# Two-layer conditioned transformer with attention, retention, Fourier mixing and gated MLP

A Trainium2 kernel in raw Bass, and a series of changes to it. Each change is traced through the code, then its result is given.

SP streams weight units into a two-half `stage` buffer, and Pool splits each 512-column slot into a high part `ring_hi` and a remainder `ring_lo` in an eight-slot ring that PE consumes with three matmuls per product. PE also builds the modulation outputs from `mod_row`, transposes the normalised heads, and runs the attention and retention matmuls in PSUM. ACT evacuates PSUM and does the transcendental work, while DVE does norms, rotary embedding and residuals. Each engine has its own instruction stream, and counting semaphores order them. The helper `need` adds the increments of earlier layers (`signals`) to a wait's own count, and `link` and `done` make DVE wait on its own steps.

## The inputs

The reference program's inputs, by name, type and shape:

~~~text
x: float32 [1, 512, 1024]
c: float32 [1, 1024]
ctx: float32 [1, 256, 1024]
c_ctx: float32 [1024]
w_mod: float32 [2, 1024, 6144]
b_mod: float32 [2, 6144]
w_in: float32 [2, 1024, 2304]
a_q_norm: float32 [2, 64]
a_k_norm: float32 [2, 64]
b_sink: float32 [2, 4]
f_mix: float32 [2, 4, 64, 64]
r_decay: float32 [2, 2, 4]
r_gn_w: float32 [2, 256]
w_out: float32 [2, 1024, 1024]
ln1_w: float32 [2, 1024]
ln1_b: float32 [2, 1024]
w_gate_up: float32 [2, 1024, 5632]
w_down: float32 [2, 2816, 1024]
ln2_w: float32 [2, 1024]
ln2_b: float32 [2, 1024]
~~~

## The kernel

This version passes the check below. Parts that the changes do not touch are left out, as marked.

~~~python
from contextlib import ExitStack
import numpy as np
import concourse.bass as bass
from concourse import mybir
ALU = mybir.AluOpType
ACT = mybir.ActivationFunctionType
F32 = mybir.dt.float32
R32 = mybir.dt.float32r
AX = mybir.AxisListType.X
P = 128
D = 1024
DEPTH = 2
CTX, SEQ = 256, 512
TOK = CTX + SEQ
NT = TOK // P
CT = CTX // P
HD = 64
FF = 2816
FC = FF // P
HALF = FC // 2
KC = D // P
GRID_W = 64
ALPHA = (2.0 * DEPTH) ** 0.25
EPS = 1e-6
NEG = -1e30
RING = 8
LAT = list(range(CT, NT))
ALL = list(range(NT))
SEGMENTS = {"modA": [0] * 8, "win": [4] * 9, "modB": [0] * 8, "modG": [0] * 4, "wout": [4] * 4, "modC": [0] * 4,
            "gu0": [4] * HALF, "dn0": [4, 4, 3] * 2, "gu1": [4] * HALF, "dn1": [4, 4, 3] * 2}
MOD_BLOCKS = {"modA": [0, 1, 2, 3], "modB": [6, 7, 8, 9], "modG": [4, 5], "modC": [10, 11]}
# ... lines 32 to 54 left out
    def rot(pos, n):
        inv = (f(10000.0) ** (-np.arange(n, dtype=f) / f(n))).astype(f)
        ang = (pos.astype(f)[:, None] * inv[None, :]).astype(f).astype(np.float64)
        return np.cos(ang), np.sin(ang)
# ... lines 59 to 82 left out
def build(nc, x, c, ctx_in, c_ctx, w_mod, b_mod, w_in, a_q_norm, a_k_norm, b_sink, f_mix, r_decay,
# ... lines 84 to 86 left out
    with stack:
        base = (nc.sbuf_base + 63) // 64 * 64
        at = [base]
        def place(name, shape, dt=F32, offset=None):
            size = int(np.prod(shape[1:])) * 4
            if offset is None:
                offset = at[0]
                at[0] += (size + 31) // 32 * 32
            return nc.alloc_sbuf_tensor_at(name, shape, dt, offset=offset)
        X = place("resid", [P, NT, D])
# ... lines 97 to 101 left out
        PR = at[0]
        at[0] += 62720
        BR = at[0]
# ... lines 105 to 134 left out
        hid = place("hid", [P, HALF, TOK], offset=PR)
        silu_g = place("silu_g", [P, 2, TOK], offset=PR + 33792)
        hs_hi = place("hs_hi", [P, 3, TOK], R32, offset=PR + 39936)
        hs_lo = place("hs_lo", [P, 3, TOK], R32, offset=PR + 49152)
        xn = place("xn", [P, 2, D], offset=PR + 39936)
        hbuf = place("hbuf", [P, 2, D], offset=PR + 48128)
        bc = place("bc", [P, 4, D], offset=BR)
        ident = place("ident", [P, P])
        rope_seq = place("rope_seq", [P, 4, 2, HD])
        padded = place("padded", [P, 4, P], offset=at[0] - 2048)
        mask = place("mask", [P, 2, P])
        mod_row = place("mod_row", [3, 2, 512])
        qk_w = place("qk_w", [P, 2, HD])
        st = place("st", [P, NT, 34])
        c_row = place("c_row", [2 * KC, P], offset=PR)
        c_silu = place("c_silu", [P, 2, KC])
        mod_col = place("mod_col", [P, 4, KC, 2])
        ssq = place("ssq", [P, NT, 6])
        rms = place("rms", [P, NT, 6])
# ... lines 154 to 169 left out
        ps = stack.enter_context(nc.psum_tensor("ps", [P, 8, 512], F32))
        sems = {}
        def sem(*name):
            key = "_".join(str(n) for n in name)
            if key not in sems:
                sems[key] = stack.enter_context(nc.semaphore(key))
            return sems[key]
        x_in, c_in, const_in = sem("x_in"), sem("c_in"), sem("const_in")
        unit_in = [sem("unit_in", 0), sem("unit_in", 1)]
        bias_row_in = [sem("bias_row_in", 0), sem("bias_row_in", 1)]
        w_hi, w_ready, ring_used, mod_used = sem("w_hi"), sem("w_ready"), sem("ring_used"), sem("mod_used")
        mod_row_ready, mod_out, mod_out_read = sem("mod_row_ready"), sem("mod_out"), sem("mod_out_read")
        c_ready = sem("c_ready")
        N_CONST = 5
        def tiles_of(l):
            return ALL if l < DEPTH - 1 else LAT
        def block_tiles(l, b):
            return tiles_of(l) if b in (2, 4) else ALL
        def pre_count(l, b, n):
            return sum(len(block_tiles(l, a)) for a in range(b)) + n + 1
        def unit_wait(e, u):
            e.wait_ge(unit_in[u % 2], 16 * UNITS[u][4])
        def unit_release_wait(e, u):
            _, n, slots, mods, _ = UNITS[u]
            e.wait_ge(w_ready, slots) if n else e.wait_ge(mod_used, mods)
        MOD_KEYS = [(*key, i) for key in ORDER for i in range(len(MOD_BLOCKS.get(key[1], ())))]
        MOD_OUT = {}
# ... lines 197 to 202 left out
        def mod_done(l, seg):
            n, k = MOD_OUT[(l, seg, len(MOD_BLOCKS[seg]) - 1)]
            return n + k
        def acc_wait(e, l, seg, p, n, nt, last_slot):
            if n == nt - 1:
                e.wait_ge(ring_used, last_slot + 1)
            else:
                need(e, seg + "_acc", l, p * (nt - 1) + n + 1)
        def win_last_slot(l, b):
            return SLOT0[(l, "win")] + (8 * b + 7 if b < 4 else 35)
        def dn_slot(l, p, j):
            return SLOT0[(l, f"dn{p // 2}")] + (p % 2) * HALF + j
# ... lines 215 to 220 left out
        def hid_slot_wait(e, l, p, j):
            n, depth = (p % 2) * HALF + j, 3 if p < 2 else 8
            if n >= depth:
                m = n - depth
                e.wait_ge(ring_used, dn_slot(l, p - p % 2 + m // HALF, m % HALF) + 1)
            elif p >= 2:
                e.wait_ge(ring_used, SLOT0[(l, "dn1")])
        def attn_items(l):
            items = []
            for g in "AB":
                for t in tiles_of(l):
                    if t < CT:
                        keys = [0, 1]
                    elif g == "A":
                        keys = ALL
                    else:
                        keys = [0, 1] + [k for k in (t - 1, t, t + 1) if CT <= k < NT]
                    items += [(g, t, h, keys) for h in range(4)]
            return items
        def ret_items(l):
            items = []
            for h in range(4):
                items += [(h, s, True) for s in ALL]
                if l < DEPTH - 1:
                    items += [(h, s, False) for s in range(CT)]
            return items
        NORMS = [("pre", 0)] + [(l, w) for l in range(DEPTH) for w in (1, 2)]
        def signals(name, l):
            if isinstance(l, tuple):
                if l[0] == "pre":
                    return 0 if name in ("var1", "sd1", "scale1", "normed") else NT
                return len(tiles_of(l[0]))
            nt, blocks = len(tiles_of(l)), [len(block_tiles(l, b)) for b in range(5)]
            n_attn, n_ret, need_ctx = len(attn_items(l)), len(ret_items(l)), l < DEPTH - 1
            return {
                "win_acc": sum(blocks) - 5, "wout_acc": 2 * (nt - 1), "dn_acc": 4 * (nt - 1),
                "pre_ready": sum(blocks), "post_ready": sum(blocks[:4]), "qk_T": sum(blocks[:4]),
                "qk_read": sum(blocks[:4]), "ssq_ready": NT, "rms_sd": NT, "qkw_in": 32 if l == 0 else 64,
                "scores_ready": n_attn, "neg_ready": n_attn, "probs_ready": n_attn, "probs_T_done": n_attn,
                "probs_T_ready": n_attn, "probs_T2_ready": sum(len(i[3]) > 4 for i in attn_items(l)),
                "values_done": n_attn, "o_read": n_attn, "o_T": 2 * nt, "o_hi": 2 * nt, "o_T_lo": 2 * nt,
                "sink_in": 16, "lg_in": 16, "lg_exp": 1, "pad_zero": 1, "q_pad": n_attn, "k_pad": n_ret, "lg_ln": 1, "delta_in": 16,
                "ret_scores": n_ret, "decayed_ready": n_ret, "ret_values": n_ret, "o_ret_ready": 4,
                "strip_arg": 4, "strip_exp": 12, "strip_ready": 4,
                "four_in": 16 * (7 if need_ctx else 6), "gn_in": 16, "mix_zero": 1, "g_done": 1, "g_ready": 1,
                "ab_done": nt, "ab_ready": nt, "gvar": nt, "gsd": nt, "y_ret_ready": nt, "y_T": nt, "y_hi": nt,
                "y_lo": nt, "four_done": 4 if need_ctx else 2, "four_hi": 4 if need_ctx else 2,
                "four_lo": 4 if need_ctx else 2, "norm_in": 64, "silu_ready": 2 * HALF, "hid_ready": 2 * HALF,
                "hid_hi": 4 * HALF, "hid_split": 4 * HALF, "wout_read": 2 * nt, "dn_read": 4 * nt,
            }[name]
        def need(e, name, l, n):
            before = NORMS[:NORMS.index(l)] if isinstance(l, tuple) else range(l)
            e.wait_ge(sem(name), n + sum(signals(name, k) for k in before))
        block = stack.enter_context(nc.Block())
        @block.sync
        def _(sp):
            def send(u, src):
                if u >= 2:
                    unit_release_wait(sp, u - 2)
                sp.dma_start(stage[:, u % 2, 0:src[1]].rearrange(src[2], **src[3]), src[0]).then_inc(unit_in[u % 2], 16)
            def rows(w, k0, n, c0, width):
                return (w[k0 * P:(k0 + n) * P, c0:c0 + width].rearrange("(k p) c -> p k c", p=P), n * width,
                        "p (k c) -> p k c", {"k": n})
            def gu_src(l, h, f):
                return w_gate_up[l, :, h * FF:(h + 1) * FF].rearrange("(k p) c -> p k c", p=P)[:, :, bass.ds(f * P, P)]
            for l, seg in ORDER:
                u0 = UNIT0[(l, seg)]
                if seg in MOD_BLOCKS:
                    for i, b in enumerate(MOD_BLOCKS[seg]):
                        m = BLOCK0[(l, seg)] + i
                        if m >= 2:
                            sp.wait_ge(mod_out, sum(MOD_OUT[MOD_KEYS[m - 2]]))
                        sp.dma_start(mod_row[2:3, m % 2, :], b_mod[l:l + 1, b * 512:(b + 1) * 512]).then_inc(bias_row_in[m % 2], 16)
                        for h in range(2):
                            send(u0 + 2 * i + h, rows(w_mod[l], 4 * h, 4, b * 512, 512))
                elif seg == "win":
                    for b in range(4):
                        for h in range(2):
                            send(u0 + 2 * b + h, rows(w_in[l], 4 * h, 4, b * 512, 512))
                    send(u0 + 8, rows(w_in[l], 0, 8, 2048, 256))
                elif seg == "wout":
                    for i in range(4):
                        send(u0 + i, rows(w_out[l], 4 * (i % 2), 4, (i // 2) * 512, 512))
                elif seg[:2] == "gu":
                    f0 = HALF * int(seg[2])
                    dst = [stage[:, q, :].rearrange("p (k g c) -> p k g c", k=KC, g=2) for q in range(2)]
                    def send_gu(e, f):
                        for h in range(2):
                            sp.dma_start(dst[(u0 + e) % 2][:, :, h, :], gu_src(l, h, f)).then_inc(unit_in[(u0 + e) % 2], 16)
                    for g in range(2):
                        unit_release_wait(sp, u0 + g - 2)
                        send_gu(g, f0 + g)
                    with sp.Fori(1, HALF // 2) as i:
                        for e in range(2):
                            sp.wait_ge(w_ready, i * 8 + (SLOT0[(l, seg)] - 8 + 4 * (e + 1)))
                            send_gu(e, i * 2 + (f0 + e))
                    unit_release_wait(sp, u0 + HALF - 3)
                    send_gu(HALF - 1, f0 + HALF - 1)
                else:
                    f0 = HALF * int(seg[2])
                    for i in range(6):
                        k0 = f0 + 4 * (i % 3)
                        send(u0 + i, rows(w_down[l], k0, SEGMENTS[seg][i], (i // 3) * 512, 512))
            for n, t in enumerate(LAT):
                sp.wait_ge(sem("x_ready"), n + 1)
                sp.dma_start(out[0, (t - CT) * P:(t - CT + 1) * P, :], X[:, t, :]).then_inc(sem("out_sent"), 16)
            sp.wait_ge(sem("out_sent"), 16 * len(LAT))
        @block.gpsimd
        def _(pool):
            def split(g, par, j, n_hi):
                nc.gpsimd.tensor_scalar(ring_hi[:, g % RING, :], stage[:, par, j * 512:(j + 1) * 512], 1.0, 0.0,
                                        ALU.mult, ALU.add).then_inc(w_hi, 1)
                pool.wait_ge(w_hi, n_hi)
                nc.gpsimd.tensor_tensor(ring_lo[:, g % RING, :], stage[:, par, j * 512:(j + 1) * 512],
                                        ring_hi[:, g % RING, :].bitcast(F32), ALU.subtract).then_inc(w_ready, 1)
            def pads(l):
                items, rets = attn_items(l), ret_items(l)
                need(pool, "qk_read", l, sum(len(block_tiles(l, b)) for b in range(4)))
                for a in range(2):
                    other = slice((1 - a) * HD, (1 - a) * HD + HD)
                    z = nc.gpsimd.memset(padded[other, 2 * a:2 * a + 2, :], 0.0)
                z.then_inc(sem("pad_zero"), 1)
                need(pool, "pad_zero", l, 1)
                for i, (g, t, h, _) in enumerate(items):
                    rows = slice((h // 2) * HD, (h // 2) * HD + HD)
                    if i >= 4:
                        need(pool, "scores_ready", l, i - 3)
                    nc.gpsimd.tensor_scalar(padded[rows, h, :], qk_attn[g][rows, h % 2, t * P:(t + 1) * P], 1.0, 0.0,
                                            ALU.mult, ALU.add).then_inc(sem("q_pad"), 1)
                need(pool, "scores_ready", l, len(items))
                for i, (h, s, _) in enumerate(rets):
                    rows = slice((h % 2) * HD, (h % 2) * HD + HD)
                    if i >= 2:
                        need(pool, "ret_scores", l, i - 1)
                    nc.gpsimd.tensor_scalar(padded[rows, 2 * (h % 2) + i % 2, :], k_ret[rows, h // 2, s * P:(s + 1) * P],
                                            1.0, 0.0, ALU.mult, ALU.add).then_inc(sem("k_pad"), 1)
            for l, seg in ORDER:
                u0, g0 = UNIT0[(l, seg)], SLOT0[(l, seg)]
                if seg == "modB":
                    pads(l)
                if seg in MOD_BLOCKS:
                    continue
                for n in SEGMENTS[seg]:
                    unit_wait(pool, u0)
                    for j in range(n):
                        if g0 >= RING:
                            pool.wait_ge(ring_used, g0 - 7)
                        split(g0, u0 % 2, j, g0 + 1)
                        g0 += 1
                    u0 += 1
        @block.tensor
        def _(pe):
            def product(o, a_hi, a_lo, b_hi, b_lo, first, last):
                nc.tensor.matmul(o, a_hi, b_hi, start=first, stop=False)
                nc.tensor.matmul(o, a_hi, b_lo, start=False, stop=False)
                return nc.tensor.matmul(o, a_lo, b_hi, start=False, stop=last)
            def mod_segment(l, seg):
                for i, b in enumerate(MOD_BLOCKS[seg]):
# ... lines 379 to 381 left out
                    for h in range(2):
                        u = UNIT0[(l, seg)] + 2 * i + h
                        unit_wait(pe, u)
                        for k in range(4):
                            mm = nc.tensor.matmul(ps[0:2, m % 2, :], c_silu[:, :, 4 * h + k],
                                                  stage[:, u % 2, k * 512:(k + 1) * 512],
                                                  start=(4 * h + k == 0), stop=(4 * h + k == 7))
                        mm.then_inc(mod_used, 1)
                    pe.wait_ge(mod_row_ready, m + 1)
                    pe.wait_ge(bias_row_in[m % 2], 16 * (m // 2 + 1))
                    n, k = MOD_OUT[(l, seg, i)]
                    for o in range(k):
                        if n + o >= 2:
                            pe.wait_ge(mod_out_read, n + o - 1)
                        bank = 2 + (n + o) % 2
                        if seg in ("modA", "modB"):
                            for q in range(4):
                                mm = nc.tensor.matmul(ps[:, bank, 2 * q:2 * q + 2], mod_row[:, m % 2, q * P:(q + 1) * P],
                                                      sel[:, 0:2], start=True, stop=True)
# ... lines 401 to 412 left out
            def project(l):
                g = SLOT0[(l, "win")]
                key = ("pre", 0) if l == 0 else (l - 1, 2)
                tp = [0]
                def tpose(b, n, t):
                    nc_ = {0: 3, 1: 3, 2: 4, 3: 2}[b]
                    need(pe, "post_ready", l, pre_count(l, b, n))
                    if tp[0] >= 2:
                        need(pe, "qk_read", l, tp[0] - 1)
                    for k in range(nc_):
                        src = post[:, tp[0] % 2, k * P:(k + 1) * P]
                        mm = nc.tensor.transpose(ps[:, 6 + tp[0] % 2, k * P:(k + 1) * P], src, ident[:, :])
                    mm.then_inc(sem("qk_T"), 1)
                    tp[0] += 1
                for b in range(5):
                    tiles = block_tiles(l, b)
                    width, ks, slots = (512, 1, 8) if b < 4 else (256, 2, 4)
                    for j in range(slots):
                        pe.wait_ge(w_ready, g + 1)
                        for n, t in enumerate(tiles):
                            if j == 0 and b == 0:
                                need(pe, "act_ready", key, n + 1)
                            elif j == 0:
                                pb = block_tiles(l, b - 1)
                                if t in pb:
                                    need(pe, "pre_ready", l, pre_count(l, b - 1, pb.index(t)))
                                else:
                                    pb = block_tiles(l, b - 2)
                                    need(pe, "pre_ready", l, pre_count(l, b - 2, pb.index(t)))
                            for q in range(ks):
                                k = ks * j + q
                                s = slice(t * P, (t + 1) * P)
                                w = slice(q * width, (q + 1) * width)
                                mm = product(ps[:, t, 0:width], act_hi[:, k, s], act_lo[:, k, s],
                                             ring_hi[:, g % RING, w], ring_lo[:, g % RING, w], k == 0, k == KC - 1)
                            if n == len(tiles) - 1:
                                mm.then_inc(ring_used, 1)
                            elif j == slots - 1:
                                mm.then_inc(sem("win_acc"), 1)
                        g += 1
                        if 0 < b < 4 and j >= 2:
                            pt = block_tiles(l, b - 1)
                            if j - 2 < len(pt):
                                tpose(b - 1, j - 2, pt[j - 2])
                for n, t in enumerate(block_tiles(l, 3)):
                    tpose(3, n, t)
            def attention(l):
                items = attn_items(l)
                tiles = tiles_of(l)
                total = len(items)
                def scores(i):
                    g, t, h, keys = items[i]
                    q = padded[:, h, :]
                    kT = qk_attn[g]
                    need(pe, "q_pad", l, i + 1)
                    bank = 2 * (i % 2)
                    if i >= 2:
                        need(pe, "probs_ready", l, i - 1)
                    runs, col = [], 0
                    for k in keys:
                        if runs and runs[-1][1] + runs[-1][2] == k and (col // 512 == runs[-1][0] // 512):
                            runs[-1][2] += 1
                        else:
                            runs.append([col, k, 1])
                        col += P
                    flat = ps[:, bank:bank + 2, :].rearrange("p b n -> p (b n)")
                    for r, (c0, k0, m) in enumerate(runs):
                        edge = g == "B" and t >= CT
                        masks = [(kk, 0 if kk < t else 1) for kk in range(k0, k0 + m) if edge and kk >= CT and kk != t]
                        mm = nc.tensor.matmul(flat[:, c0:c0 + m * P], q, kT[:, 2, k0 * P:(k0 + m) * P],
                                              start=True, stop=not masks, skip_group_check=True)
                        for a, (kk, which) in enumerate(masks):
                            o = c0 + (kk - k0) * P
                            mm = nc.tensor.matmul(flat[:, o:o + P], ident[:, :], mask[:, which, :],
                                                  start=False, stop=(a == len(masks) - 1), skip_group_check=True)
                    mm.then_inc(sem("scores_ready"), 1)
                def transpose_probs(i):
                    _, _, _, keys = items[i]
                    need(pe, "probs_ready", l, i + 1)
# ... lines 492 to 500 left out
                def values(i):
                    g, t, h, keys = items[i]
                    need(pe, "probs_T_ready", l, i + 1)
                    n = sum(len(items[a][3]) > 4 for a in range(i + 1))
                    if n:
                        need(pe, "probs_T2_ready", l, n)
                    if i >= 2:
                        need(pe, "o_read", l, i - 1)
                    for a, k in enumerate(keys):
                        mm = nc.tensor.matmul(ps[:, 6 + i % 2, 0:HD], probs_T[:, i % 2, a * P:(a + 1) * P],
                                              v_attn[g][:, k, (h // 2) * HD:(h // 2 + 1) * HD],
                                              start=(a == 0), stop=(a == len(keys) - 1))
                    mm.then_inc(sem("values_done"), 1)
# ... lines 514 to 528 left out
                    if s >= 4 and (s - 4) % 4 == 3 and s - 4 < total:
                        out_T((s - 4) // 4)
            def retention(l):
                items = ret_items(l)
                per = len(items) // 4
                need_ctx = l < DEPTH - 1
                n_t = len(tiles_of(l))
                def scores(i):
                    h, s, lat = items[i]
                    cols = slice(CTX, TOK) if lat else slice(0, CTX)
                    need(pe, "k_pad", l, i + 1)
                    if i >= 2:
                        need(pe, "decayed_ready", l, i - 1)
                    elif i == 0:
                        need(pe, "probs_ready", l, len(attn_items(l)))
                    mm = nc.tensor.matmul(ps[:, i % 2, 0:cols.stop - cols.start], padded[:, 2 * (h % 2) + i % 2, :],
                                          q_ret[:, h // 2, cols], start=True, stop=True)
                    mm.then_inc(sem("ret_scores"), 1)
                def values(i):
                    h, s, lat = items[i]
                    need(pe, "decayed_ready", l, i + 1)
                    first = i % per == 0
                    if first and h >= 2:
                        need(pe, "o_ret_ready", l, h - 1)
                    queries = range(4) if lat else range(2)
                    for a in queries:
                        col = (a if lat else 4 + a) * HD
                        mm = nc.tensor.matmul(ps[:, 2 + h % 2, col:col + HD], decayed[:, i % 2, a * P:(a + 1) * P],
                                              v_ret[:, s, h * HD:(h + 1) * HD], start=(first and a == 0),
                                              stop=(i % per == per - 1 and a == queries[-1]), skip_group_check=True)
                    mm.then_inc(sem("ret_values"), 1)
# ... lines 560 to 610 left out
            def mix_out(l):
# ... lines 612 to 618 left out
                for j in range(8):
                    pe.wait_ge(w_ready, g + 1)
                    for n, t in enumerate(tiles):
                        s = slice(t * P, (t + 1) * P)
                        mm = product(ps[:, t, :], act_hi[:, j, s], act_lo[:, j, s], ring_hi[:, g % RING, :],
                                     ring_lo[:, g % RING, :], j == 0, j == 7)
                        if n == nt - 1:
                            mm.then_inc(ring_used, 1)
                        elif j == 7:
                            mm.then_inc(sem("wout_acc"), 1)
                    g += 1
                last_pass(l, key, tiles, "wout", 1, g, 8, lambda j, s: (act_hi[:, j, s], act_lo[:, j, s]), None)
            def last_pass(l, key, tiles, seg, p, g, m, left, ready):
                nt = len(tiles)
                for n, t in enumerate(tiles):
# ... lines 634 to 636 left out
                    for j in range(8):
                        if n == 0:
                            pe.wait_ge(w_ready, g + j + 1)
                            if ready:
                                ready(j)
# ... lines 642 to 644 left out
                        if n == nt - 1:
                            mm.then_inc(ring_used, 1)
                        elif j == 7:
                            mm.then_inc(sem(seg + "_acc"), 1)
# ... lines 649 to 653 left out
            def gate_up(l, fh):
# ... lines 655 to 658 left out
                def chunk(g, f, i, slot_base, hid_base, first_pair):
# ... lines 660 to 662 left out
                    for j in range(4):
                        pe.wait_ge(w_ready, slot_base + j)
                        for q in range(2):
                            k = 2 * j + q
                            for gu in range(2):
                                w = slice(q * 256 + gu * P, q * 256 + (gu + 1) * P)
                                wh, wl = ring_hi[:, (g + j) % RING, w], ring_lo[:, (g + j) % RING, w]
                                for r in range(parts):
                                    o = ps[:, bank + 2 * gu + r, 0:width]
                                    s = slice(lo_col + r * width, lo_col + (r + 1) * width)
                                    mm = product(o, wh, wl, act_hi[:, k, s], act_lo[:, k, s], k == 0, k == 7)
                        mm.then_inc(ring_used, 1)
                if fh == 0:
                    need(pe, "act_ready", (l, 1), len(tiles_of(l)))
# ... lines 677 to 685 left out
            def down(l, fh):
                tiles = tiles_of(l)
                nt = len(tiles)
                for dh in range(2):
                    p = 2 * fh + dh
                    n_outer = 3 if p == 3 else HALF
                    for j in range(n_outer):
                        g = dn_slot(l, p, j)
                        pe.wait_ge(w_ready, g + 1)
                        need(pe, "hid_split", l, p * HALF + j + 1)
                        a_hi, a_lo = hid_slot(p, j)
                        for n, t in enumerate(tiles):
# ... lines 698 to 705 left out
                            if n == nt - 1:
                                mm.then_inc(ring_used, 1)
                            elif j == HALF - 1:
                                mm.then_inc(sem("dn_acc"), 1)
# ... lines 710 to 714 left out
            pe.wait_ge(sem("c_row_ready"), 1)
            nc.tensor.transpose(ps[:, 0, 0:2 * KC], c_row[:, :], ident[0:2 * KC, 0:2 * KC]).then_inc(sem("c_T"), 1)
            pe.wait_ge(c_ready, 1)
            mod_segment(0, "modA")
            for n in range(NT):
                transposes(("pre", 0), n)
            for l in range(DEPTH):
# ... lines 722 to 724 left out
                mod_segment(l, "modB")
                pe.wait_ge(mod_out_read, mod_done(l, "modB"))
                need(pe, "qk_read", l, sum(len(block_tiles(l, b)) for b in range(4)))
                attention(l)
# ... lines 729 to 746 left out
        def _(act):
# ... lines 748 to 794 left out
            def project(l):
                tp = [0]
                def read_T(b, n, t):
                    need(act, "qk_T", l, tp[0] + 1)
                    src = ps[:, 6 + tp[0] % 2, :].rearrange("p (k t) -> p k t", t=P)
                    s = slice(t * P, (t + 1) * P)
                    if b < 2:
                        ins = a.activation(qk_attn["AB"[b]][:, :, s], src[:, 0:3, :], ACT.Copy)
                    elif b == 2:
                        a.activation(u_four[:, :, s], src[:, 0:2, :], ACT.Copy)
                        ins = a.activation(q_ret[:, :, s], src[:, 2:4, :], ACT.Copy)
                    else:
                        ins = a.activation(k_ret[:, :, s], src[:, 0:2, :], ACT.Copy)
                    ins.then_inc(sem("qk_read"), 1)
                    tp[0] += 1
                for b in range(5):
                    if 0 < b < 4:
                        if b == 1:
                            for n, t in enumerate(ALL):
                                need(act, "ssq_ready", l, n + 1)
                                a.activation(rms[:, t, :], ssq[:, t, :], ACT.Sqrt, bias=eps[:, :], scale=1.0 / HD).then_inc(sem("rms_sd"), 1)
                        for n, t in enumerate(block_tiles(l, b - 1)):
                            read_T(b - 1, n, t)
                    tiles = block_tiles(l, b)
                    for n, t in enumerate(tiles):
                        if n == len(tiles) - 1:
                            act.wait_ge(ring_used, win_last_slot(l, b) + 1)
                        else:
                            need(act, "win_acc", l, sum(len(block_tiles(l, q)) - 1 for q in range(b)) + n + 1)
                        if 0 < b < 4:
                            need(act, "post_ready", l, pre_count(l, b - 1, len(block_tiles(l, b - 1)) - 1))
                        acc = ps[:, t, :]
                        if b < 2:
                            a.activation(v_attn["AB"[b]][:, t, :], acc[:, 384:512], ACT.Copy)
                            ins = a.activation(pre[:, t, 0:384], acc[:, 0:384], ACT.Copy)
                        elif b == 2:
                            ins = a.activation(pre[:, t, :], acc, ACT.Copy)
                        elif b == 3:
                            a.activation(v_ret[:, t, :], acc[:, 256:512], ACT.Copy)
                            ins = a.activation(pre[:, t, 0:256], acc[:, 0:256], ACT.Copy)
                        else:
                            ins = a.activation(gate_ret[:, t, :], acc[:, 0:256], ACT.Silu)
                        ins.then_inc(sem("pre_ready"), 1)
                for n, t in enumerate(block_tiles(l, 3)):
                    read_T(3, n, t)
# ... lines 840 to 875 left out
            def retention(l):
# ... lines 877 to 879 left out
                need(act, "lg_in", l, 16)
                a.activation(lg_raw[:, :], lg_raw[:, :], ACT.Exp, scale=-1.0).then_inc(sem("lg_exp"), 1)
                need(act, "lg_exp", l, 1)
                a.activation(lg_raw[:, :], lg_raw[:, :], ACT.Ln, bias=1.0).then_inc(sem("lg_ln"), 1)
                def strips(h):
                    if h >= 2:
# ... lines 886 to 893 left out
                def head_out(h):
                    need(act, "ret_values", l, per * (h + 1))
                    src = ps[:, 2 + h % 2, :].rearrange("p (t v) -> p t v", v=HD)
                    if need_ctx:
                        a.activation(o_ret[:, 0:CT, h * HD:(h + 1) * HD], src[:, 4:6, :], ACT.Copy, scale=0.125)
                    a.activation(o_ret[:, CT:NT, h * HD:(h + 1) * HD], src[:, 0:4, :], ACT.Copy, scale=0.125).then_inc(sem("o_ret_ready"), 1)
                strips(0)
                strips(1)
# ... lines 902 to 905 left out
            def fourier(l):
# ... lines 907 to 909 left out
                if need_ctx:
                    act.dma_start(dft_ctx[:, :, :, :], tab["dft_ctx"]).then_inc(sem("four_in"), 16)
                act.dma_start(chan[:, :, :], tab["chan"]).then_inc(sem("four_in"), 16)
                need(act, "mix_zero", l, 1)
                for g in range(4):
# ... lines 915 to 920 left out
                def group_sd(n):
                    need(act, "gvar", l, n + 1)
                    a.activation(gsd[:, n % 2, :], gmv[:, n % 2, :, 1], ACT.Sqrt, bias=eps[:, :]).then_inc(sem("gsd"), 1)
# ... lines 924 to 941 left out
            def load_norm(l, w, b):
                act.dma_start(bc[:, 2, :], w[l].partition_broadcast(P)).then_inc(sem("norm_in"), 16)
                act.dma_start(bc[:, 3, :], b[l].partition_broadcast(P)).then_inc(sem("norm_in"), 16)
            def gate_half(l, fh):
# ... lines 946 to 948 left out
                def chunk(e, done, free):
                    act.wait_ge(ring_used, done)
                    if free is not None:
                        need(act, "hid_ready", l, free)
# ... lines 953 to 961 left out
            def down_hi(l, fh):
                cols = slice(0 if l < DEPTH - 1 else CTX, TOK)
                need(act, "hid_ready", l, (fh + 1) * HALF)
                for p in (2 * fh, 2 * fh + 1):
                    for j in range(HALF):
                        hid_slot_wait(act, l, p, j)
                        a.activation(hid_slot(p, j)[0][:, cols], hid[:, j, cols], ACT.Copy).then_inc(sem("hid_hi"), 1)
            act.dma_start(c_row[0:KC, :], c[0].rearrange("(k p) -> k p", p=P)).then_inc(c_in, 16)
            act.dma_start(c_row[KC:2 * KC, :], c_ctx.rearrange("(k p) -> k p", p=P)).then_inc(c_in, 16)
            act.dma_start(sel[:, :], tab["sel"]).then_inc(const_in, 16)
            act.dma_start(ident[:, :], tab["ident"]).then_inc(const_in, 16)
            act.dma_start(rope_seq[:, :, :, :], tab["rope_seq"]).then_inc(const_in, 16)
            act.dma_start(mask[:, :, :], tab["mask"]).then_inc(const_in, 16)
            act.dma_start(rope_grid[:, :, :, :], tab["rope_grid"]).then_inc(const_in, 16)
            act.dma_start(X[:, CT:NT, :], x[0].rearrange("(t p) d -> p t d", p=P)).then_inc(x_in, 16)
            act.dma_start(X[:, 0:CT, :], ctx_in[0].rearrange("(t p) d -> p t d", p=P)).then_inc(x_in, 16)
            act.wait_ge(c_in, 32)
# ... lines 979 to 983 left out
            act.wait_ge(sem("eps_ready"), 1)
            norm_steps(("pre", 0), ALL, False)
            for l in range(DEPTH):
                tiles = tiles_of(l)
                nt = len(tiles)
                act.dma_start(qk_w[:, 0, :], a_q_norm[l].partition_broadcast(P)).then_inc(sem("qkw_in"), 16)
                act.dma_start(qk_w[:, 1, :], a_k_norm[l].partition_broadcast(P)).then_inc(sem("qkw_in"), 16)
                if l > 0:
                    act.dma_start(rope_grid[:, :, :, :], tab["rope_grid"]).then_inc(sem("qkw_in"), 16)
                    act.dma_start(rope_seq[:, :, :, :], tab["rope_seq"]).then_inc(sem("qkw_in"), 16)
                act.dma_start(sink[:, :], b_sink[l].partition_broadcast(P)).then_inc(sem("sink_in"), 16)
                act.dma_start(lg_raw[:, :], r_decay[l].rearrange("a b -> (a b)").partition_broadcast(P)).then_inc(sem("lg_in"), 16)
                project(l)
                mod_segment(l, "modB")
                need(act, "sink_in", l, 16)
                need(act, "post_ready", l, pre_count(l, 3, NT - 1))
                attention(l)
                need(act, "values_done", l, len(attn_items(l)))
                need(act, "o_T", l, 2 * nt)
                act.dma_start(delta[:, :], tab["delta"]).then_inc(sem("delta_in"), 16)
                act.dma_start(dft_lat[:, :, :, :], tab["dft_lat"]).then_inc(sem("four_in"), 16)
                retention(l)
                fourier(l)
# ... lines 1007 to 1020 left out
        def _(dve):
            v = nc.vector
            step_no = [0]
            def link(ins):
                step_no[0] += 1
                ins.then_inc(sem("dve_step"), 1)
                dve.wait_ge(sem("dve_step"), step_no[0])
            raised = {}
            def done(ins, name):
                raised[name] = raised.get(name, 0) + 1
                ins.then_inc(sem(name), 1)
                dve.wait_ge(sem(name), raised[name])
            def low(dst, src, high):
                return v.tensor_tensor(dst, src, high.bitcast(F32), ALU.subtract)
# ... lines 1035 to 1103 left out
            def project(l):
                tp = [0]
                def by_head(q):
                    return q[:, 0:256].rearrange("p (a b d) -> p a b d", a=2, b=2)
                def by_key_head(q):
                    return q[:, 0:256].rearrange("p (b a d) -> p a b d", a=2, b=2)
                def rotate(dst, src, heads, grid, t):
                    table = (rope_grid if grid else rope_seq)[:, t - CT, :, :]
                    s3 = src.rearrange("p (h d) -> p h d", d=HD)
                    axes, part = (2, 16) if grid else (1, 32)
                    n = heads * HD
                    pat = "p (h a s d) -> p h a s d"
                    sw = dict(a=axes, s=2, d=part)
                    t5 = tmp2[:, 0:n].rearrange(pat, **sw)
                    s5 = src.rearrange(pat, **sw)
                    sin = table[:, 1, :].rearrange("p (a s d) -> p a s d", **sw)
                    for s in range(2):
                        ins = v.tensor_tensor(t5[:, :, :, s, :], s5[:, :, :, 1 - s, :],
                                              sin[:, :, s, :].unsqueeze(1).to_broadcast([P, heads, axes, part]), ALU.mult)
                    link(ins)
                    link(v.tensor_tensor(s3, s3, table[:, 0, :].unsqueeze(1).to_broadcast([P, heads, HD]), ALU.mult))
                    if heads == 6:
                        v.tensor_tensor(by_key_head(dst), by_head(src), by_head(tmp2), ALU.add)
                        return v.tensor_tensor(dst[:, 256:384], src[:, 256:384], tmp2[:, 256:384], ALU.add)
                    return v.tensor_tensor(dst, src, tmp2[:, 0:n], ALU.add)
                def arrange(b, n, t):
                    lat = t >= CT
                    o = post[:, tp[0] % 2, :]
                    if tp[0] >= 2:
# ... lines 1133 to 1156 left out
                        if lat:
                            v.tensor_copy(o[:, 0:256], src[:, 0:256])
                            ins = rotate(o[:, 256:512], src[:, 256:512], 4, False, t)
                        else:
                            ins = v.tensor_copy(o, src)
                    else:
                        ins = rotate(o[:, 0:256], src[:, 0:256], 4, False, t) if lat else v.tensor_copy(o[:, 0:256], src[:, 0:256])
                    done(ins, "post_ready")
                    tp[0] += 1
                need(dve, "qkw_in", l, 32 if l == 0 else 64)
                for b in range(4):
                    tiles = block_tiles(l, b)
                    if b == 0:
                        for n, t in enumerate(tiles):
                            need(dve, "pre_ready", l, n + 1)
                            link(v.tensor_tensor(tmp2[:, 0:384], pre[:, t, 0:384], pre[:, t, 0:384], ALU.mult))
                            done(v.reduce_sum(ssq[:, t, :], tmp2[:, 0:384].rearrange("p (h d) -> p h d", d=HD), AX), "ssq_ready")
                    for n, t in enumerate(tiles):
                        need(dve, "pre_ready", l, pre_count(l, b, n))
# ... lines 1176 to 1354 left out
                def first_1(n, t):
                    residual(l, "wout", 1, n, t, nt, last + 8, 1, True)
                    need(dve, "wout_read", l, nt + n + 1)
                def first_2(n, t):
                    residual(l, "dn", 3, n, t, nt, dn_slot(l, 3, HALF - 1), 1, False)
                    need(dve, "dn_read", l, 3 * nt + n + 1)
# ... lines 1361 to 1367 left out
_INS = ["x", "c", "ctx", "c_ctx", "w_mod", "b_mod", "w_in", "a_q_norm", "a_k_norm", "b_sink", "f_mix", "r_decay",
        "r_gn_w", "w_out", "ln1_w", "ln1_b", "w_gate_up", "w_down", "ln2_w", "ln2_b"]
_OUTS = [((1, SEQ, D), "float32")]
def kernel(**inputs):
# ... lines 1372 to 1377 left out
    for name in _INS:
        a = _np.ascontiguousarray(inputs[name])
        arrays[f"in_{name}_dram"] = a
        args.append(nc.dram_tensor(f"in_{name}_dram", a.shape, _mybir.dt.from_np(a.dtype), kind="ExternalInput").ap())
    for i, (shape, dtype) in enumerate(_OUTS):
        dt = _mybir.dt.from_np(_np.dtype(dtype))
        args.append(nc.dram_tensor(f"out_{i}_dram", shape, dt, kind="ExternalOutput").ap())
# ... lines 1385 to 1389 left out
~~~

## The check

Each version is built for the chip and then run in the instruction-level simulator with its race detector on. The run must end, and the outputs must be finite and agree with the reference within bounds. A version can fail by a data race (a PSUM bank conflict among them), a semaphore race, a deadlock, NaN or inf, wrong values, a read of memory that it has not written, or a refusal by the build. The simulator fills memory that was never written with NaN and refuses most reads of bytes that still belong to an earlier tile.

## Change 1, to the kernel above

~~~diff
--- before.py
+++ after.py
@@ -328,8 +328,7 @@
         @block.gpsimd
         def _(pool):
             def split(g, par, j, n_hi):
-                nc.gpsimd.tensor_scalar(ring_hi[:, g % RING, :], stage[:, par, j * 512:(j + 1) * 512], 1.0, 0.0,
-                                        ALU.mult, ALU.add).then_inc(w_hi, 1)
+                nc.gpsimd.tensor_copy(ring_hi[:, g % RING, :], stage[:, par, j * 512:(j + 1) * 512]).then_inc(w_hi, 1)
                 pool.wait_ge(w_hi, n_hi)
                 nc.gpsimd.tensor_tensor(ring_lo[:, g % RING, :], stage[:, par, j * 512:(j + 1) * 512],
                                         ring_hi[:, g % RING, :].bitcast(F32), ALU.subtract).then_inc(w_ready, 1)
~~~

In `split`, the GpSimd multiply-by-one-and-add-zero that fills a `ring_hi` slot from `stage` becomes a `tensor_copy`, with the same increment of `w_hi`. Two things are to be checked: whether the copy leaves in `ring_hi` a float32r value that the matmuls and the `ring_lo` subtraction can use as before, and whether `w_hi` still rises once per slot, ahead of that subtraction.

`split` runs once per ring slot, and the new line writes the same 512 columns of `ring_hi[:, g % RING, :]` from the same columns of `stage`. The old operands `1.0, 0.0` with `ALU.mult, ALU.add` returned the input's number, so both forms convert one fp32 number to the destination's dtype on the write. The subtraction reads the stored value through `.bitcast(F32)` and leaves `stage` minus that value in `ring_lo`. High and low parts still add up to the staged weight as closely as before when `product` uses them.

`.then_inc(w_hi, 1)` sits on the copy. For slot `g0` the call passes `g0 + 1`, a count that needs slot `g0`'s own copy, and `pool.wait_ge(w_hi, n_hi)` stands between copy and subtraction. The Trainium skill's GPSIMD page says completion gates whatever waits on an instruction's semaphore, so the subtraction finds the slot filled.

PE waits on `w_ready`, which the subtraction raises, so both parts are there. Slot `g0` waits for `ring_used` at `g0 - 7`, the release of slot `g0 - 8` in the ring of eight.

Verdict: it passes the check.

Result: the version passed the check.

## Change 2, to the kernel above

~~~diff
--- before.py
+++ after.py
@@ -141,7 +141,6 @@
         bc = place("bc", [P, 4, D], offset=BR)
         ident = place("ident", [P, P])
         rope_seq = place("rope_seq", [P, 4, 2, HD])
-        padded = place("padded", [P, 4, P], offset=at[0] - 2048)
         mask = place("mask", [P, 2, P])
         mod_row = place("mod_row", [3, 2, 512])
         qk_w = place("qk_w", [P, 2, HD])
@@ -333,31 +332,8 @@
                 pool.wait_ge(w_hi, n_hi)
                 nc.gpsimd.tensor_tensor(ring_lo[:, g % RING, :], stage[:, par, j * 512:(j + 1) * 512],
                                         ring_hi[:, g % RING, :].bitcast(F32), ALU.subtract).then_inc(w_ready, 1)
-            def pads(l):
-                items, rets = attn_items(l), ret_items(l)
-                need(pool, "qk_read", l, sum(len(block_tiles(l, b)) for b in range(4)))
-                for a in range(2):
-                    other = slice((1 - a) * HD, (1 - a) * HD + HD)
-                    z = nc.gpsimd.memset(padded[other, 2 * a:2 * a + 2, :], 0.0)
-                z.then_inc(sem("pad_zero"), 1)
-                need(pool, "pad_zero", l, 1)
-                for i, (g, t, h, _) in enumerate(items):
-                    rows = slice((h // 2) * HD, (h // 2) * HD + HD)
-                    if i >= 4:
-                        need(pool, "scores_ready", l, i - 3)
-                    nc.gpsimd.tensor_scalar(padded[rows, h, :], qk_attn[g][rows, h % 2, t * P:(t + 1) * P], 1.0, 0.0,
-                                            ALU.mult, ALU.add).then_inc(sem("q_pad"), 1)
-                need(pool, "scores_ready", l, len(items))
-                for i, (h, s, _) in enumerate(rets):
-                    rows = slice((h % 2) * HD, (h % 2) * HD + HD)
-                    if i >= 2:
-                        need(pool, "ret_scores", l, i - 1)
-                    nc.gpsimd.tensor_scalar(padded[rows, 2 * (h % 2) + i % 2, :], k_ret[rows, h // 2, s * P:(s + 1) * P],
-                                            1.0, 0.0, ALU.mult, ALU.add).then_inc(sem("k_pad"), 1)
             for l, seg in ORDER:
                 u0, g0 = UNIT0[(l, seg)], SLOT0[(l, seg)]
-                if seg == "modB":
-                    pads(l)
                 if seg in MOD_BLOCKS:
                     continue
                 for n in SEGMENTS[seg]:
@@ -462,9 +438,9 @@
                 total = len(items)
                 def scores(i):
                     g, t, h, keys = items[i]
-                    q = padded[:, h, :]
+                    rows = slice((h // 2) * HD, (h // 2) * HD + HD)
+                    q = qk_attn[g][rows, h % 2, t * P:(t + 1) * P]
                     kT = qk_attn[g]
-                    need(pe, "q_pad", l, i + 1)
                     bank = 2 * (i % 2)
                     if i >= 2:
                         need(pe, "probs_ready", l, i - 1)
@@ -479,7 +455,7 @@
                     for r, (c0, k0, m) in enumerate(runs):
                         edge = g == "B" and t >= CT
                         masks = [(kk, 0 if kk < t else 1) for kk in range(k0, k0 + m) if edge and kk >= CT and kk != t]
-                        mm = nc.tensor.matmul(flat[:, c0:c0 + m * P], q, kT[:, 2, k0 * P:(k0 + m) * P],
+                        mm = nc.tensor.matmul(flat[:, c0:c0 + m * P], q, kT[rows, 2, k0 * P:(k0 + m) * P],
                                               start=True, stop=not masks, skip_group_check=True)
                         for a, (kk, which) in enumerate(masks):
                             o = c0 + (kk - k0) * P
@@ -535,14 +511,14 @@
                 n_t = len(tiles_of(l))
                 def scores(i):
                     h, s, lat = items[i]
+                    rows = slice((h % 2) * HD, (h % 2) * HD + HD)
                     cols = slice(CTX, TOK) if lat else slice(0, CTX)
-                    need(pe, "k_pad", l, i + 1)
                     if i >= 2:
                         need(pe, "decayed_ready", l, i - 1)
                     elif i == 0:
                         need(pe, "probs_ready", l, len(attn_items(l)))
-                    mm = nc.tensor.matmul(ps[:, i % 2, 0:cols.stop - cols.start], padded[:, 2 * (h % 2) + i % 2, :],
-                                          q_ret[:, h // 2, cols], start=True, stop=True)
+                    mm = nc.tensor.matmul(ps[:, i % 2, 0:cols.stop - cols.start], k_ret[rows, h // 2, s * P:(s + 1) * P],
+                                          q_ret[rows, h // 2, cols], start=True, stop=True)
                     mm.then_inc(sem("ret_scores"), 1)
                 def values(i):
                     h, s, lat = items[i]
@@ -990,7 +966,6 @@
                 act.dma_start(qk_w[:, 1, :], a_k_norm[l].partition_broadcast(P)).then_inc(sem("qkw_in"), 16)
                 if l > 0:
                     act.dma_start(rope_grid[:, :, :, :], tab["rope_grid"]).then_inc(sem("qkw_in"), 16)
-                    act.dma_start(rope_seq[:, :, :, :], tab["rope_seq"]).then_inc(sem("qkw_in"), 16)
                 act.dma_start(sink[:, :], b_sink[l].partition_broadcast(P)).then_inc(sem("sink_in"), 16)
                 act.dma_start(lg_raw[:, :], r_decay[l].rearrange("a b -> (a b)").partition_broadcast(P)).then_inc(sem("lg_in"), 16)
                 project(l)
@@ -1163,7 +1138,7 @@
                         ins = rotate(o[:, 0:256], src[:, 0:256], 4, False, t) if lat else v.tensor_copy(o[:, 0:256], src[:, 0:256])
                     done(ins, "post_ready")
                     tp[0] += 1
-                need(dve, "qkw_in", l, 32 if l == 0 else 64)
+                need(dve, "qkw_in", l, 32 if l == 0 else 48)
                 for b in range(4):
                     tiles = block_tiles(l, b)
                     if b == 0:
~~~

The zero-padded `padded` buffer and Pool's `pads` go, score matmuls read 64-partition slices directly, and layer 1 no longer reloads `rope_seq`. Two things are to be checked: whether the sliced operands of both `scores` functions match by head and are ready without `q_pad` and `k_pad`, and whether `rope_seq` keeps its table until layer 1 with `qkw_in` waits matching the remaining loads.

In `pads`, a padded operand held `qk_attn[g][rows, h % 2, ...]` in 64 partitions and zeros in the other 64, so half of the contraction added nothing. The new matmuls take the same `rows` on both sides: `(h // 2) * HD` for `q` and `kT`, `(h % 2) * HD` for `k_ret` and `q_ret`. Both operands start at partition 0 or 64, row positions that the Trainium skill's TensorE page allows. In `read_T`, the writes of `qk_attn`, `q_ret` and `k_ret` carry the `qk_read` increments, and PE waits for that count over blocks 0 to 3 ahead of `attention(l)`. The operands match and are ready.

`rope_seq` takes 4 × 2 × 64 × 4 = 2048 bytes, and `padded` sat at `at[0] - 2048`, exactly those bytes. With it gone, the load counted on `const_in` survives into layer 1. Layer 1 now issues two `qk_w` loads and one `rope_grid` load, 48 increments after layer 0's 32. `need` adds layer 0's 32 to the wait's 48, giving 80, every increment issued. The unedited layer-1 entry is never summed, because `range(1)` stops at layer 0.

Verdict: it passes the check.

Result: the version passed the check.

## Change 3, on top of change 2

~~~diff
--- before.py
+++ after.py
@@ -175,7 +175,7 @@
             return sems[key]
         x_in, c_in, const_in = sem("x_in"), sem("c_in"), sem("const_in")
         unit_in = [sem("unit_in", 0), sem("unit_in", 1)]
-        bias_row_in = [sem("bias_row_in", 0), sem("bias_row_in", 1)]
+        bias_row_in = sem("bias_row_in")
         w_hi, w_ready, ring_used, mod_used = sem("w_hi"), sem("w_ready"), sem("ring_used"), sem("mod_used")
         mod_row_ready, mod_out, mod_out_read = sem("mod_row_ready"), sem("mod_out"), sem("mod_out_read")
         c_ready = sem("c_ready")
@@ -254,11 +254,11 @@
             return {
                 "win_acc": sum(blocks) - 5, "wout_acc": 2 * (nt - 1), "dn_acc": 4 * (nt - 1),
                 "pre_ready": sum(blocks), "post_ready": sum(blocks[:4]), "qk_T": sum(blocks[:4]),
-                "qk_read": sum(blocks[:4]), "ssq_ready": NT, "rms_sd": NT, "qkw_in": 32 if l == 0 else 64,
+                "qk_read": sum(blocks[:4]), "ssq_ready": NT, "rms_sd": NT, "qkw_in": 32 if l == 0 else 48,
                 "scores_ready": n_attn, "neg_ready": n_attn, "probs_ready": n_attn, "probs_T_done": n_attn,
                 "probs_T_ready": n_attn, "probs_T2_ready": sum(len(i[3]) > 4 for i in attn_items(l)),
                 "values_done": n_attn, "o_read": n_attn, "o_T": 2 * nt, "o_hi": 2 * nt, "o_T_lo": 2 * nt,
-                "sink_in": 16, "lg_in": 16, "lg_exp": 1, "pad_zero": 1, "q_pad": n_attn, "k_pad": n_ret, "lg_ln": 1, "delta_in": 16,
+                "sink_in": 16, "lg_in": 16, "lg_exp": 1, "lg_ln": 1, "delta_in": 16,
                 "ret_scores": n_ret, "decayed_ready": n_ret, "ret_values": n_ret, "o_ret_ready": 4,
                 "strip_arg": 4, "strip_exp": 12, "strip_ready": 4,
                 "four_in": 16 * (7 if need_ctx else 6), "gn_in": 16, "mix_zero": 1, "g_done": 1, "g_ready": 1,
@@ -289,7 +289,7 @@
                         m = BLOCK0[(l, seg)] + i
                         if m >= 2:
                             sp.wait_ge(mod_out, sum(MOD_OUT[MOD_KEYS[m - 2]]))
-                        sp.dma_start(mod_row[2:3, m % 2, :], b_mod[l:l + 1, b * 512:(b + 1) * 512]).then_inc(bias_row_in[m % 2], 16)
+                        sp.dma_start(mod_row[2:3, m % 2, :], b_mod[l:l + 1, b * 512:(b + 1) * 512]).then_inc(bias_row_in, 16)
                         for h in range(2):
                             send(u0 + 2 * i + h, rows(w_mod[l], 4 * h, 4, b * 512, 512))
                 elif seg == "win":
@@ -327,8 +327,7 @@
         @block.gpsimd
         def _(pool):
             def split(g, par, j, n_hi):
-                nc.gpsimd.tensor_scalar(ring_hi[:, g % RING, :], stage[:, par, j * 512:(j + 1) * 512], 1.0, 0.0,
-                                        ALU.mult, ALU.add).then_inc(w_hi, 1)
+                nc.gpsimd.tensor_copy(ring_hi[:, g % RING, :], stage[:, par, j * 512:(j + 1) * 512]).then_inc(w_hi, 1)
                 pool.wait_ge(w_hi, n_hi)
                 nc.gpsimd.tensor_tensor(ring_lo[:, g % RING, :], stage[:, par, j * 512:(j + 1) * 512],
                                         ring_hi[:, g % RING, :].bitcast(F32), ALU.subtract).then_inc(w_ready, 1)
@@ -336,7 +335,19 @@
                 u0, g0 = UNIT0[(l, seg)], SLOT0[(l, seg)]
                 if seg in MOD_BLOCKS:
                     continue
-                for n in SEGMENTS[seg]:
+                if seg[:2] == "gu":
+                    pairs = HALF // 2
+                    with pool.Fori(0, pairs) as i:
+                        for e in range(2):
+                            pool.wait_ge(unit_in[(u0 + e) % 2], i * 32 + 16 * UNITS[u0 + e][4])
+                            for j in range(4):
+                                g = g0 + 4 * e + j
+                                pool.wait_ge(ring_used, i * 8 + (g - 7))
+                                split(g, (u0 + e) % 2, j, i * 8 + (g + 1))
+                    u0, g0, counts = u0 + 2 * pairs, g0 + 8 * pairs, [4]
+                else:
+                    counts = SEGMENTS[seg]
+                for n in counts:
                     unit_wait(pool, u0)
                     for j in range(n):
                         if g0 >= RING:
@@ -364,7 +375,7 @@
                                                   start=(4 * h + k == 0), stop=(4 * h + k == 7))
                         mm.then_inc(mod_used, 1)
                     pe.wait_ge(mod_row_ready, m + 1)
-                    pe.wait_ge(bias_row_in[m % 2], 16 * (m // 2 + 1))
+                    pe.wait_ge(bias_row_in, 16 * (m + 1))
                     n, k = MOD_OUT[(l, seg, i)]
                     for o in range(k):
                         if n + o >= 2:
~~~

The two `bias_row_in` semaphores become one, `split` uses `tensor_copy`, Pool's gate/up splitting becomes a `Fori` loop, and `signals` entries are updated. Two things are to be checked: whether `bias_row_in` reaching `16 * (m + 1)` proves that block m's row is in `mod_row`, and whether the loop's `unit_in`, `ring_used` and `w_hi` thresholds equal the unrolled ones in every iteration.

SP issues one row DMA of 16 increments per block, and its guard, `if m >= 2`, waits only for the outputs of block `m - 2`. Between the rows of blocks 0 and 1 stand just the `send` calls for units 0 and 1, which skip `unit_release_wait`. Both loads into `mod_row[2:3, m % 2, :]` can therefore be in flight together, and both raise the one `bias_row_in`.

For block 0 PE waits for `16 * (m + 1)` = 16. Block 1's increments alone can supply that in place of block 0's; the Trainium skill's DMA page describes a later DMA's engine completions filling an earlier one's count. The matmuls on `mod_row[:, m % 2, ...]` then read partition 2. The count does not prove the row, and the wait is a semaphore race.

The loop is in order. With `HALF` = 11 it makes five passes of two units, and `counts` adds the eleventh. Two DMAs per unit lift each `unit_in` by 32 per pass, eight slots lift `ring_used` and `w_hi` by 8, and `g % RING` is unchanged.

Verdict: it fails with a semaphore race.

Result: the version failed with a semaphore race.

~~~text
SemaphoreRace: PE (I-1795) waits for semaphore $105 bias_row_in >= 16, which can be met by SP (I-122) (incremented it to 16) and also by SP (I-125) (incremented it to 32): on hardware the wait may pass after either.
~~~

## Change 4, on top of change 2

~~~diff
--- before.py
+++ after.py
@@ -254,11 +254,11 @@
             return {
                 "win_acc": sum(blocks) - 5, "wout_acc": 2 * (nt - 1), "dn_acc": 4 * (nt - 1),
                 "pre_ready": sum(blocks), "post_ready": sum(blocks[:4]), "qk_T": sum(blocks[:4]),
-                "qk_read": sum(blocks[:4]), "ssq_ready": NT, "rms_sd": NT, "qkw_in": 32 if l == 0 else 64,
+                "qk_read": sum(blocks[:4]), "ssq_ready": NT, "rms_sd": NT, "qkw_in": 32 if l == 0 else 48,
                 "scores_ready": n_attn, "neg_ready": n_attn, "probs_ready": n_attn, "probs_T_done": n_attn,
                 "probs_T_ready": n_attn, "probs_T2_ready": sum(len(i[3]) > 4 for i in attn_items(l)),
                 "values_done": n_attn, "o_read": n_attn, "o_T": 2 * nt, "o_hi": 2 * nt, "o_T_lo": 2 * nt,
-                "sink_in": 16, "lg_in": 16, "lg_exp": 1, "pad_zero": 1, "q_pad": n_attn, "k_pad": n_ret, "lg_ln": 1, "delta_in": 16,
+                "sink_in": 16, "lg_in": 16, "lg_exp": 1, "lg_ln": 1, "delta_in": 16,
                 "ret_scores": n_ret, "decayed_ready": n_ret, "ret_values": n_ret, "o_ret_ready": 4,
                 "strip_arg": 4, "strip_exp": 12, "strip_ready": 4,
                 "four_in": 16 * (7 if need_ctx else 6), "gn_in": 16, "mix_zero": 1, "g_done": 1, "g_ready": 1,
@@ -327,8 +327,7 @@
         @block.gpsimd
         def _(pool):
             def split(g, par, j, n_hi):
-                nc.gpsimd.tensor_scalar(ring_hi[:, g % RING, :], stage[:, par, j * 512:(j + 1) * 512], 1.0, 0.0,
-                                        ALU.mult, ALU.add).then_inc(w_hi, 1)
+                nc.gpsimd.tensor_copy(ring_hi[:, g % RING, :], stage[:, par, j * 512:(j + 1) * 512]).then_inc(w_hi, 1)
                 pool.wait_ge(w_hi, n_hi)
                 nc.gpsimd.tensor_tensor(ring_lo[:, g % RING, :], stage[:, par, j * 512:(j + 1) * 512],
                                         ring_hi[:, g % RING, :].bitcast(F32), ALU.subtract).then_inc(w_ready, 1)
@@ -1095,7 +1094,6 @@
                     for s in range(2):
                         ins = v.tensor_tensor(t5[:, :, :, s, :], s5[:, :, :, 1 - s, :],
                                               sin[:, :, s, :].unsqueeze(1).to_broadcast([P, heads, axes, part]), ALU.mult)
-                    link(ins)
                     link(v.tensor_tensor(s3, s3, table[:, 0, :].unsqueeze(1).to_broadcast([P, heads, HD]), ALU.mult))
                     if heads == 6:
                         v.tensor_tensor(by_key_head(dst), by_head(src), by_head(tmp2), ALU.add)
~~~

In `rotate`, the `link` after the two sine multiplies is removed; `split` also uses `tensor_copy`, and `signals` entries are updated. Two things are to be checked: whether the sine multiplies' reads of `src` are ordered before the in-place multiply overwrites `s3`, and whether the remaining `link` makes all of `tmp2` complete before the additions read it.

In `rotate`, the two sine multiplies read `s5`, a view of `src`, and write the halves of `t5` in `tmp2`. The next instruction multiplies `s3`, another view of `src`, in place. Neither sine multiply carries an increment of its own; `link(ins)` gave the second one a `dve_step` increment and made DVE wait for it. Call the count before them n. Without that line DVE has waited only for n when the in-place multiply is issued, and n + 1 is raised by the overwriting instruction itself. No semaphore wait puts the reads of `src` before the write of `s3`, so the overwrite is a data race.

The Trainium skill's VectorE page measures stale data for a read after a write. This is a write after a read, so the failure rests on the detector's rule that on DVE a wait or an explicit drain must cover the earlier readers.

The additions are covered. Their `link` waits for the in-place multiply, third in a Vector queue that is strict FIFO, and the version it starts from likewise let one increment stand for the unmarked `s = 0` multiply ahead of it.

Verdict: it fails with a data race.

Result: the version failed with a data race.

~~~text
RaceCondition: Single-core race (core 0)
WRITE(tmp1_67) without proper synchronization with prior op READ(tmp1_67) which is DVE instruction #111, but this WRITE is only synchronized with DVE instructions through #110.
Prior Instruction I-12092 : DVE TensorTensor wait:S[dve_step]>=26 out=[dt.float32@tmp2_68_set:[[512, 128], [32, 12], [1, 16]]] in=[dt.float32@tmp1_67_set+16:[[512, 128], [32, 12], [1, 16]], dt.float32@rope_grid_65_set+64:[[512, 128], [0, 6], [32, 2], [1, 16]]] op=AluOpType.mult 
Current Instruction I-12094 : DVE TensorTensor out=[dt.float32@tmp1_67_set:[[512, 128], [1, 384]]] in=[dt.float32@tmp1_67_set:[[512, 128], [1, 384]], dt.float32@rope_grid_65_set:[[512, 128], [0, 6], [1, 64]]] op=AluOpType.mult  update:S[dve_step]++1
~~~

## Change 5, on top of change 2

~~~diff
--- before.py
+++ after.py
@@ -175,7 +175,7 @@
             return sems[key]
         x_in, c_in, const_in = sem("x_in"), sem("c_in"), sem("const_in")
         unit_in = [sem("unit_in", 0), sem("unit_in", 1)]
-        bias_row_in = [sem("bias_row_in", 0), sem("bias_row_in", 1)]
+        bias_row_in = sem("bias_row_in")
         w_hi, w_ready, ring_used, mod_used = sem("w_hi"), sem("w_ready"), sem("ring_used"), sem("mod_used")
         mod_row_ready, mod_out, mod_out_read = sem("mod_row_ready"), sem("mod_out"), sem("mod_out_read")
         c_ready = sem("c_ready")
@@ -254,11 +254,11 @@
             return {
                 "win_acc": sum(blocks) - 5, "wout_acc": 2 * (nt - 1), "dn_acc": 4 * (nt - 1),
                 "pre_ready": sum(blocks), "post_ready": sum(blocks[:4]), "qk_T": sum(blocks[:4]),
-                "qk_read": sum(blocks[:4]), "ssq_ready": NT, "rms_sd": NT, "qkw_in": 32 if l == 0 else 64,
+                "qk_read": sum(blocks[:4]), "ssq_ready": NT, "rms_sd": NT, "qkw_in": 32 if l == 0 else 48,
                 "scores_ready": n_attn, "neg_ready": n_attn, "probs_ready": n_attn, "probs_T_done": n_attn,
                 "probs_T_ready": n_attn, "probs_T2_ready": sum(len(i[3]) > 4 for i in attn_items(l)),
                 "values_done": n_attn, "o_read": n_attn, "o_T": 2 * nt, "o_hi": 2 * nt, "o_T_lo": 2 * nt,
-                "sink_in": 16, "lg_in": 16, "lg_exp": 1, "pad_zero": 1, "q_pad": n_attn, "k_pad": n_ret, "lg_ln": 1, "delta_in": 16,
+                "sink_in": 16, "lg_in": 16, "lg_exp": 1, "lg_ln": 1, "delta_in": 16,
                 "ret_scores": n_ret, "decayed_ready": n_ret, "ret_values": n_ret, "o_ret_ready": 4,
                 "strip_arg": 4, "strip_exp": 12, "strip_ready": 4,
                 "four_in": 16 * (7 if need_ctx else 6), "gn_in": 16, "mix_zero": 1, "g_done": 1, "g_ready": 1,
@@ -289,7 +289,7 @@
                         m = BLOCK0[(l, seg)] + i
                         if m >= 2:
                             sp.wait_ge(mod_out, sum(MOD_OUT[MOD_KEYS[m - 2]]))
-                        sp.dma_start(mod_row[2:3, m % 2, :], b_mod[l:l + 1, b * 512:(b + 1) * 512]).then_inc(bias_row_in[m % 2], 16)
+                        sp.dma_start(mod_row[2:3, m % 2, :], b_mod[l:l + 1, b * 512:(b + 1) * 512]).then_inc(bias_row_in, 16)
                         for h in range(2):
                             send(u0 + 2 * i + h, rows(w_mod[l], 4 * h, 4, b * 512, 512))
                 elif seg == "win":
@@ -327,8 +327,7 @@
         @block.gpsimd
         def _(pool):
             def split(g, par, j, n_hi):
-                nc.gpsimd.tensor_scalar(ring_hi[:, g % RING, :], stage[:, par, j * 512:(j + 1) * 512], 1.0, 0.0,
-                                        ALU.mult, ALU.add).then_inc(w_hi, 1)
+                nc.gpsimd.tensor_copy(ring_hi[:, g % RING, :], stage[:, par, j * 512:(j + 1) * 512]).then_inc(w_hi, 1)
                 pool.wait_ge(w_hi, n_hi)
                 nc.gpsimd.tensor_tensor(ring_lo[:, g % RING, :], stage[:, par, j * 512:(j + 1) * 512],
                                         ring_hi[:, g % RING, :].bitcast(F32), ALU.subtract).then_inc(w_ready, 1)
@@ -336,7 +335,20 @@
                 u0, g0 = UNIT0[(l, seg)], SLOT0[(l, seg)]
                 if seg in MOD_BLOCKS:
                     continue
-                for n in SEGMENTS[seg]:
+                if seg[:2] == "gu":
+                    pairs = HALF // 2
+                    with pool.Fori(0, pairs) as i:
+                        for e in range(2):
+                            pool.wait_ge(unit_in[(u0 + e) % 2], i * 32 + 16 * UNITS[u0 + e][4])
+                            for j in range(4):
+                                g = g0 + 4 * e + j
+                                pool.wait_ge(ring_used, i * 8 + (g - 7))
+                                pool.wait_ge(w_ready, g0)
+                                split(g, (u0 + e) % 2, j, i * 8 + (g + 1))
+                    u0, g0, counts = u0 + 2 * pairs, g0 + 8 * pairs, [4]
+                else:
+                    counts = SEGMENTS[seg]
+                for n in counts:
                     unit_wait(pool, u0)
                     for j in range(n):
                         if g0 >= RING:
@@ -364,7 +376,7 @@
                                                   start=(4 * h + k == 0), stop=(4 * h + k == 7))
                         mm.then_inc(mod_used, 1)
                     pe.wait_ge(mod_row_ready, m + 1)
-                    pe.wait_ge(bias_row_in[m % 2], 16 * (m // 2 + 1))
+                    pe.wait_ge(bias_row_in, 16 * (m + 1))
                     n, k = MOD_OUT[(l, seg, i)]
                     for o in range(k):
                         if n + o >= 2:
~~~

One `bias_row_in` semaphore replaces two, `split` uses `tensor_copy`, `signals` entries are updated, and Pool's gate/up splitting becomes a `Fori` loop with an added `w_ready` wait. Two things are to be checked: whether the loop's waits, `w_ready` at `g0` included, can be met and match the unrolled thresholds, and whether `bias_row_in` at `16 * (m + 1)` proves that block m's row is in `mod_row`.

With `HALF` = 11, `pairs` is 5: five passes of two units with four slots each, then one unit from `counts`, which makes 44 slots. Each gate/up unit is two DMAs of 16, so a parity of `unit_in` rises by 32 per pass, as `i * 32` says. Slot `g + 8 * i` needs `ring_used` at `i * 8 + (g - 7)` and `w_hi` at `i * 8 + (g + 1)`, the unrolled numbers, and keeps its `g % RING`. The added `pool.wait_ge(w_ready, g0)` asks for the increments of slots 0 to `g0 - 1`, whose subtractions stand earlier on Pool's own queue and depend on nothing behind the wait. The loop can proceed.

SP's row DMA for block m waits only `if m >= 2`, and then for block `m - 2`. The `send` calls between the rows of blocks 0 and 1 are for units 0 and 1, which skip `unit_release_wait`, so the two rows can be in flight together, both adding 16 to the one `bias_row_in`. PE's wait for block 0 is for 16, which block 1's row can satisfy alone; the Trainium skill's DMA page gives this overlap for two DMAs sharing a semaphore. The count does not prove row 0: a semaphore race.

Verdict: it fails with a semaphore race.

Result: the version failed with a semaphore race.

~~~text
SemaphoreRace: PE (I-1827) waits for semaphore $105 bias_row_in >= 16, which can be met by SP (I-122) (incremented it to 16) and also by SP (I-125) (incremented it to 32): on hardware the wait may pass after either.
~~~
